# Two-layer forward pass: mLSTM, differential attention and mixture-of-experts blocks

A Trainium2 kernel in raw Bass, and a series of changes to it. Each change is traced through the code, then its result is given.

The kernel programs each engine's queue by hand, with semaphores as the only order between engines. Each of its two layers mixes tokens (mLSTM, then differential attention) and then runs a mixture of 32 experts, whose weights stream through a 12-slot ring loaded by the sync engine. The expert loop has 8 turns of 4 experts and 2 token tiles, so 8 steps a turn and 64 a layer, numbered by `step`. In a step the tensor engine writes gate and up values to bank 4 or 5, scalar applies Silu into `sg_sb`, vector forms the gated product in `a_sb`, the tensor engine transposes it into bank 6 or 7, scalar copies that to `aT`, and the down matmuls add into banks 0 to 3. The slots alternate with `k % 2`, and `gu_mm`, `silu_done`, `a_ready`, `a_T` and `aT_ready` each count one per step.

## The inputs

The reference program's inputs, by name, type and shape:

~~~text
x: float32 [1, 256, 1024]
norm_mix: float32 [2, 1024]
norm_ffn: float32 [2, 1024]
ml_w_in: float32 [1, 1024, 6152]
ml_conv: float32 [1, 4, 2048]
ml_b_i: float32 [1, 4]
ml_b_f: float32 [1, 4]
ml_norm: float32 [1, 2048]
ml_w_out: float32 [1, 2048, 1024]
da_w_in: float32 [1, 1024, 3072]
da_lq1: float32 [1, 64]
da_lk1: float32 [1, 64]
da_lq2: float32 [1, 64]
da_lk2: float32 [1, 64]
da_norm: float32 [1, 128]
da_w_out: float32 [1, 1024, 1024]
moe_w_group: float32 [2, 1024, 4]
moe_b_group: float32 [2, 4]
moe_w_expert: float32 [2, 1024, 32]
moe_b_expert: float32 [2, 32]
moe_w_gu: float32 [2, 32, 1024, 512]
moe_w_down: float32 [2, 32, 256, 1024]
final_norm: float32 [1024]
~~~

## The kernel

This version passes the check below. Parts that the changes do not touch are left out, as marked.

~~~python
import math
from contextlib import ExitStack
import concourse.bass as bass
from concourse import mybir
F32 = mybir.dt.float32
ALU = mybir.AluOpType
ACT = mybir.ActivationFunctionType
AX_X = mybir.AxisListType.X
P = 128
D = 1024
T = 256
NT = T // P
DC = D // P
EPS = 1e-6
HM = 4
DQK = 256
DV = 512
QC = 2 * HM * DQK // P
VM = HM * DV
VC = VM // P
TAPS = 4
HA = 8
DH = 64
DVA = 128
DA_EPS = 1e-5
G = 4
EG = 8
E = G * EG
F = D // 4
LOGITS = G + E
BIG = 1e30
LAMBDA_INIT = 0.8 - 0.6 * math.exp(-0.3 * 1)
UNIT = 2048
RING = 12
UE = 3
EB = RING // UE
TURNS = E // EB
U_ML_IN = 24
U_ML_OUT = 8
U_MOE = UE * E
U_DA_IN = 12
U_DA_OUT = 4
# ... lines 43 to 47 left out
U_ALL = U0_MOE1 + U_MOE
C_CONV = 0
C_MLN = TAPS * QC
C_DAN = C_MLN + VC
N_COLS = C_DAN + 1
def program(nc, x, norm_mix, norm_ffn, ml_w_in, ml_conv, ml_b_i, ml_b_f, ml_norm, ml_w_out,
# ... lines 54 to 56 left out
    with ExitStack() as ctx:
        def sb(name, shape, dt=F32):
            return ctx.enter_context(nc.sbuf_tensor(name, shape, dt))
        def sem(name):
            return ctx.enter_context(nc.semaphore(name))
# ... lines 62 to 103 left out
        ps = ctx.enter_context(nc.psum_tensor("ps", [P, 8, 512], F32))
# ... lines 105 to 160 left out
        silu_done = sem("silu_done")
        a_ready = sem("a_ready")
        a_T = sem("a_T")
        aT_ready = sem("aT_ready")
        moe_mm = sem("moe_mm")
        down_mm = sem("down_mm")
# ... lines 167 to 183 left out
        def unit(u):
            return ring[:, u % RING, :]
        def unit_is_there(eng, u):
            eng.wait_ge(unit_loaded[u % RING], 16 * (u // RING + 1))
        block = ctx.enter_context(nc.Block())
        @block.sync
        def _(sp):
            def load(u, src, shape):
                if u >= RING:
                    sp.wait_ge(unit_used, u - RING + 1)
                dst = unit(u).rearrange("p (c n) -> p c n", c=shape)
                sp.dma_start(dst, src).then_inc(unit_loaded[u % RING], 16)
            def load_in(u0, w, blocks):
                for nb in range(blocks):
                    for k in range(2):
                        load(u0 + 2 * nb + k, w[:, 4 * k:4 * k + 4, nb * 512:(nb + 1) * 512], 4)
            def load_out(u0, w, units):
                for k in range(units):
                    load(u0 + k, w[:, 2 * k:2 * k + 2, :], 2)
            def load_moe(u0, layer):
                gu = moe_w_gu[layer].rearrange("e (p c) f -> e p c f", c=DC)
                dn = moe_w_down[layer].rearrange("e (p c) n -> e p c n", c=2)
                with sp.Fori(0, TURNS) as turn:
                    for j in range(EB):
                        for k in range(UE):
                            u = u0 + UE * j + k
                            e = bass.ds(turn * EB + j, 1)
                            src = gu[e, :, 4 * k:4 * k + 4, :] if k < 2 else dn[e, :, :, :]
                            sp.wait_ge(unit_used, turn * RING + (u - RING + 1))
                            sp.dma_start(unit(u).rearrange("p (c n) -> p c n", c=src.shape[2]),
                                         src.rearrange("e p c f -> (e p) c f")
# ... lines 215 to 231 left out
            def done(ins):
                steps[0] += 1
                ins.then_inc(pool_step, 1)
                pool.wait_ge(pool_step, steps[0])
# ... lines 236 to 253 left out
        def _(act):
# ... lines 255 to 270 left out
            def norm(n):
                for i in range(NT):
                    if n == 0:
                        act.wait_ge(x_loaded, 16 * NT)
                    else:
                        act.wait_ge(res_done, 4 * n)
                    nc.scalar.activation(xn[:, i, :], xres[:, i, :], ACT.Square,
                                         accum_out=st[:, i:i + 1]).then_inc(squares, 1)
                act.wait_ge(ms_ready, n + 1)
                nc.scalar.activation(st[:, 4:4 + NT], st[:, 2:2 + NT], ACT.Sqrt).then_inc(root_ready, 1)
            def evac_T(n, g_col):
                for b in range(0, DC // 2, 2):
                    act.wait_ge(xn_T, 4 * n + b + 1)
                    for c in (2 * b, 2 * b + 1):
                        nc.scalar.mul(xT[:, c, :], ps[:, 4 + b, c % 2 * T:(c % 2 + 1) * T], g_col[:, c:c + 1]).then_inc(xT_act, 1)
            norm(0)
            act.wait_ge(consts_loaded, CONSTS)
            evac_T(0, g_mix[:, 0, :])
            act.wait_ge(gate_pre, 1)
            nc.scalar.activation(gr[:, 2, :], gr[:, 1, :], ACT.Exp, scale=-1.0).then_inc(act_step, 1)
            act.wait_ge(act_step, 1)
            nc.scalar.activation(gr[:, 3, :], gr[:, 2, :], ACT.Ln, bias=1.0).then_inc(gate_exp, 1)
            act.wait_ge(gate_rows, 1)
            nc.scalar.activation(gr[:, 7, :], gr[:, 6, :], ACT.Exp, scale=-1.0).then_inc(gate_emt, 1)
            for c in range(QC):
                act.wait_ge(conv_done, c + 1)
                nc.scalar.activation(qkT[:, c, :], conv_u[:, c % 2, :], ACT.Silu).then_inc(qk_ready, 1)
            for hb in range(HM):
                for i in range(NT):
                    act.wait_ge(vo_mm, 2 * hb + i + 1)
                    nc.scalar.copy(v_sb[:, i, hb * DV:(hb + 1) * DV], ps[:, (2 * hb + i) % 8, :]).then_inc(vo_read, 1)
            for hb in range(HM):
                for i in range(NT):
                    act.wait_ge(vo_mm, 8 + 2 * hb + i + 1)
                    nc.scalar.activation(og[:, i, hb * DV:(hb + 1) * DV], ps[:, (2 * hb + i) % 8, :],
                                         ACT.Sigmoid).then_inc(vo_read, 1)
            act.wait_ge(gate_cols, 1)
            for h in range(HM):
                act.wait_ge(dm_ready, h + 1)
                nc.scalar.activation(wT[:, h % 2, 0:256], wT[:, h % 2, 0:256], ACT.Exp, bias=gc[:, 0, h:h + 1]).then_inc(wt_ready, 1)
                nc.scalar.activation(wT[:, h % 2, 256:384], wT[:, h % 2, 256:384], ACT.Exp, bias=gc[:, 1, h:h + 1]).then_inc(wt_ready, 1)
                for i in range(NT):
                    k = 2 * h + i
                    act.wait_ge(h_ready, k + 1)
                    nc.scalar.activation(xn[:, i, 0:DV], work[:, i, :], ACT.Square,
                                         accum_out=st[:, 8 + i:9 + i]).then_inc(hsq, 1)
                act.wait_ge(hms, h + 1)
                nc.scalar.activation(st[:, 12:14], st[:, 10:12], ACT.Sqrt).then_inc(hroot, 1)
            for b in range(0, VC // 2, 2):
                act.wait_ge(y_T, b + 1)
                for c in (2 * b, 2 * b + 1):
                    nc.scalar.mul(yT[:, c, :], ps[:, 4 + b % 4, c % 2 * T:(c % 2 + 1) * T], par[:, C_MLN + c:C_MLN + c + 1]).then_inc(yT_act, 1)
            def moe(layer):
                n = 2 * layer + 1
                norm(n)
                evac_T(n, g_ffn[:, layer, :])
                act.wait_ge(gneg, layer + 1)
                for i in range(NT):
                    nc.scalar.activation(rt[:, 0, i, 0:G], lg[:, i, 0:G], ACT.Exp, bias=st[:, 18 + i:19 + i],
                                         accum_out=st[:, 20 + i:21 + i]).then_inc(gsum, 1)
                act.wait_ge(ediff, layer + 1)
                nc.scalar.activation(st[:, 28:30], st[:, 26:28], ACT.Exp).then_inc(eexp, 1)
                with act.Fori(0, TURNS) as turn:
                    for j in range(EB):
                        for i in range(NT):
                            k = 2 * j + i
                            step = turn * (2 * EB) + (layer * 2 * E + k)
                            act.wait_ge(gu_mm, step + 1)
                            if layer or k >= 2:
                                act.wait_ge(a_ready, step - 1)
                            else:
                                act.wait_ge(a_ready, turn * (2 * EB))
                            nc.scalar.activation(sg_sb[:, k % 2, :], ps[:, 4 + k % 2, 0:F], ACT.Silu).then_inc(silu_done, 1)
                            act.wait_ge(a_T, step + 1)
                            nc.scalar.copy(aT[:, k % 2, :, :], ps[:, 6 + k % 2, 0:2 * P].rearrange("p (c t) -> p c t", c=2)).then_inc(aT_ready, 1)
            moe(0)
            act.wait_ge(lam_p, 2)
            nc.scalar.activation(lam_s[:, 2:4], lam_s[:, 0:2], ACT.Exp).then_inc(lam_e, 1)
            norm(2)
            evac_T(2, g_mix[:, 1, :])
            for c in range(QC):
                act.wait_ge(qk_mm, QC + c + 1)
                nc.scalar.copy(qkT[:, c, :], ps[:, c % 8, 0:T]).then_inc(qk_ready, 1)
            for hb in range(2):
                for i in range(NT):
                    act.wait_ge(vo_mm, 16 + 2 * hb + i + 1)
                    nc.scalar.copy(vA[:, i, hb * 512:(hb + 1) * 512], ps[:, (2 * hb + i) % 8, :]).then_inc(vo_read, 1)
            for h in range(HA):
                for i in range(NT):
                    s = 2 * h + i
                    kn = P * (i + 1)
                    act.wait_ge(asc_max, s + 1)
                    for c in range(2):
                        nc.scalar.activation(work[:, s % 2, c * T:c * T + kn], work[:, s % 2, c * T:c * T + kn], ACT.Exp,
                                             bias=st[:, 32 + 2 * (s % 2) + c:33 + 2 * (s % 2) + c], scale=DH ** -0.5,
                                             accum_out=st[:, 36 + 2 * (s % 2) + c:37 + 2 * (s % 2) + c]).then_inc(aex, 1)
                act.wait_ge(aw_T, h + 1)
                nc.scalar.copy(sT[:, h % 2, :], ps[:, 4 + h % 2, 0:384]).then_inc(awT_ready, 1)
                act.wait_ge(apv, h + 1)
                for i in range(NT):
                    nc.scalar.activation(conv_u[:, 0, 0:DVA], ps[:, 6 + h % 2, i * P:(i + 1) * P], ACT.Square,
                                         accum_out=st[:, 40 + HA * i + h:41 + HA * i + h]).then_inc(act_step, 1)
                    act.wait_ge(act_step, 1 + 2 * h + i + 1)
                nc.scalar.copy(og[:, 0:2, h * DVA:(h + 1) * DVA], ps[:, 6 + h % 2, 0:2 * P].rearrange("p (i v) -> p i v", i=2)).then_inc(apv_read, 1)
            act.wait_ge(hms, HM + 1)
            nc.scalar.activation(st[:, 40:56], st[:, 40:56], ACT.Sqrt).then_inc(hroot, 1)
            for b in range(0, HA // 2, 2):
                act.wait_ge(y_T, VC // 2 + b + 1)
                for c in (2 * b, 2 * b + 1):
                    nc.scalar.mul(yT[:, c, :], ps[:, 4 + b % 4, c % 2 * T:(c % 2 + 1) * T], lam_s[:, 6:7]).then_inc(yT_act, 1)
            moe(1)
            norm(4)
        @block.vector
        def _(dve):
            steps = [0]
            def done(ins):
                steps[0] += 1
                ins.then_inc(dve_step, 1)
                dve.wait_ge(dve_step, steps[0])
            def norm(n):
                dve.wait_ge(squares, NT * (n + 1))
                nc.vector.tensor_scalar(st[:, 2:4], st[:, 0:2], 1.0 / D, EPS, ALU.mult, ALU.add).then_inc(ms_ready, 1)
                dve.wait_ge(root_ready, n + 1)
                done(nc.vector.reciprocal(st[:, 6:8], st[:, 4:6]))
                for i in range(NT):
                    if n < 4:
                        nc.vector.tensor_scalar(xn[:, i, :], xres[:, i, :], st[:, 6 + i:7 + i], None, ALU.mult).then_inc(xn_ready, 1)
                    else:
                        nc.vector.scalar_tensor_tensor(out=xn[:, i, :], in0=xres[:, i, :], scalar=st[:, 6 + i:7 + i],
                                                       in1=g_fin[:], op0=ALU.mult, op1=ALU.mult).then_inc(out_ready, 1)
            def evac_T(n, g_col):
                for b in range(1, DC // 2, 2):
                    dve.wait_ge(xn_T, 4 * n + b + 1)
                    for c in (2 * b, 2 * b + 1):
                        nc.vector.tensor_scalar(xT[:, c, :], ps[:, 4 + b, c % 2 * T:(c % 2 + 1) * T], g_col[:, c:c + 1], None,
                                                ALU.mult).then_inc(xT_dve, 1)
            def residual(n, signal, count):
                dve.wait_ge(signal, count)
                for i in range(NT):
                    for half in range(2):
                        sl = xres[:, i, half * 512:(half + 1) * 512]
                        nc.vector.tensor_tensor(sl, sl, ps[:, 2 * i + half, :], ALU.add).then_inc(res_done, 1)
# ... lines 413 to 433 left out
            for c in range(QC):
# ... lines 435 to 439 left out
                for tap in range(TAPS - 1, -1, -1):
# ... lines 441 to 447 left out
                    if lag < TAPS - 1:
                        done(ins)
                    else:
                        ins.then_inc(conv_done, 1)
            dve.wait_ge(gate_cols_mm, 1)
# ... lines 453 to 455 left out
            for h in range(HM):
                b = h % 2
                R = ps[:, h // 2, (h % 2) * T:(h % 2 + 1) * T]
# ... lines 459 to 492 left out
                for c in (2 * b, 2 * b + 1):
                    nc.vector.tensor_scalar(yT[:, c, :], ps[:, 4 + b % 4, c % 2 * T:(c % 2 + 1) * T],
                                            par[:, C_MLN + c:C_MLN + c + 1], None, ALU.mult).then_inc(yT_dve, 1)
            residual(0, mix_mm, 1)
            def moe(layer):
                n = 2 * layer + 1
                norm(n)
                evac_T(n, g_ffn[:, layer, :])
                dve.wait_ge(log_mm, layer + 1)
                done(nc.vector.tensor_tensor(lg[:], ps[:, 4, 0:NT * LOGITS].rearrange("p (i k) -> p i k", i=NT),
                                             b_rout[:, layer, :, :], ALU.add))
                gl = lg[:, :, 0:G]
                done(nc.vector.tensor_reduce(st[:, 16:18], gl, AX_X, ALU.max))
                nc.vector.tensor_scalar(st[:, 18:20], st[:, 16:18], -1.0, None, ALU.mult).then_inc(gneg, 1)
                def first_max(dst, vals, mx, k, tmp):
                    done(nc.vector.tensor_tensor(tmp, vals, mx.rearrange("p (i o) -> p i o", o=1).to_broadcast([P, NT, k]), ALU.is_equal))
                    done(nc.vector.tensor_tensor(tmp, tmp, rank_w[:, E - k:E].rearrange("p (o k) -> p o k", o=1).to_broadcast([P, NT, k]), ALU.mult))
                    done(nc.vector.tensor_reduce(st[:, 22:24], tmp, AX_X, ALU.max))
                    done(nc.vector.tensor_tensor(dst, tmp, st[:, 22:24].rearrange("p (i o) -> p i o", o=1).to_broadcast([P, NT, k]), ALU.is_equal))
                ghot = rt[:, 1, :, 0:G]
                first_max(ghot, gl, st[:, 16:18], G, rt[:, 1, :, G:2 * G])
                done(nc.vector.tensor_scalar(rt[:, 1, :, 8:8 + G], ghot, 1.0, BIG, ALU.subtract, ALU.mult))
                m32 = rt[:, 2, :, :]
                for i in range(NT):
                    done(nc.vector.tensor_tensor(m32[:, i, :].rearrange("p (g e) -> p g e", g=G),
                                                 lg[:, i, G:].rearrange("p (g e) -> p g e", g=G),
                                                 rt[:, 1, i, 8:8 + G].rearrange("p (g o) -> p g o", o=1).to_broadcast([P, G, EG]), ALU.add))
                done(nc.vector.tensor_reduce(st[:, 24:26], m32, AX_X, ALU.max))
                first_max(rt[:, 3, :, :], m32, st[:, 24:26], E, rt[:, 5, :, :])
                done(nc.vector.scalar_tensor_tensor(out=m32, in0=rt[:, 3, :, :], scalar=-2 * BIG, in1=m32, op0=ALU.mult, op1=ALU.add))
                done(nc.vector.tensor_reduce(st[:, 30:32], m32, AX_X, ALU.max))
                first_max(rt[:, 4, :, :], m32, st[:, 30:32], E, rt[:, 5, :, :])
                nc.vector.tensor_tensor(st[:, 26:28], st[:, 30:32], st[:, 24:26], ALU.subtract).then_inc(ediff, 1)
                dve.wait_ge(eexp, layer + 1)
                dve.wait_ge(gsum, 2 * layer + 2)
                done(nc.vector.tensor_scalar(st[:, 24:26], st[:, 28:30], 1.0, None, ALU.add))
                done(nc.vector.tensor_tensor(st[:, 24:26], st[:, 24:26], st[:, 20:22], ALU.mult))
                done(nc.vector.reciprocal(st[:, 16:18], st[:, 24:26]))
                done(nc.vector.tensor_tensor(st[:, 30:32], st[:, 16:18], st[:, 28:30], ALU.mult))
                for i in range(NT):
                    done(nc.vector.tensor_scalar(rt[:, 5, i, :], rt[:, 3, i, :], st[:, 16 + i:17 + i], None, ALU.mult))
                    ins = nc.vector.scalar_tensor_tensor(out=gate[:, i, :], in0=rt[:, 4, i, :], scalar=st[:, 30 + i:31 + i],
                                                         in1=rt[:, 5, i, :], op0=ALU.mult, op1=ALU.add)
                    ins.then_inc(gate_ready, 1)
                nc.vector.memset(ps[:, 0:4, :], 0.0).then_inc(acc_zero, 1)
                dve.wait_ge(gate_ready, 2 * layer + 2)
                with dve.Fori(0, TURNS) as turn:
                    for j in range(EB):
                        for i in range(NT):
                            k = 2 * j + i
                            step = turn * (2 * EB) + (layer * 2 * E + k)
                            dve.wait_ge(silu_done, step + 1)
                            if layer or k >= 2:
                                dve.wait_ge(a_T, step - 1)
                            else:
                                dve.wait_ge(a_T, turn * (2 * EB))
                            nc.vector.scalar_tensor_tensor(out=a_sb[:, k % 2, :], in0=sg_sb[:, k % 2, :],
                                                           scalar=gate[:, i, bass.ds(turn * EB + j, 1)],
                                                           in1=ps[:, 4 + k % 2, F:2 * F],
                                                           op0=ALU.mult, op1=ALU.mult).then_inc(a_ready, 1)
                residual(n, moe_mm, layer + 1)
            moe(0)
            for n in range(2):
                nc.vector.tensor_tensor_reduce(out=work[:, 0, n * DH:(n + 1) * DH], in0=lam_in[:, 2 * n, :], in1=lam_in[:, 2 * n + 1, :],
                                               scale=1.0, scalar=0.0, op0=ALU.mult, op1=ALU.add,
                                               accum_out=lam_s[:, n:n + 1]).then_inc(lam_p, 1)
            dve.wait_ge(lam_e, 1)
            done(nc.vector.tensor_tensor(lam_s[:, 4:5], lam_s[:, 3:4], lam_s[:, 2:3], ALU.subtract))
            done(nc.vector.tensor_scalar(lam_s[:, 5:6], lam_s[:, 4:5], -LAMBDA_INIT, None, ALU.add))
            done(nc.vector.tensor_scalar(lam_s[:, 6:7], par[:, C_DAN:C_DAN + 1], 1.0 - LAMBDA_INIT, None, ALU.mult))
            norm(2)
            evac_T(2, g_mix[:, 1, :])
            for h in range(HA):
                for i in range(NT):
                    s = 2 * h + i
                    kn = P * (i + 1)
                    b = s % 2
                    sc = work[:, b, :].rearrange("p (c k) -> p c k", c=2)
                    dve.wait_ge(asc_mm, s + 1)
                    for c in range(2):
                        nc.vector.tensor_tensor(sc[:, c, 0:kn], ps[:, 2 * b + c, 0:kn], neg_qk[:, T - kn:T], ALU.add).then_inc(asc_masked, 1)
                    dve.wait_ge(asc_masked, 2 * s + 2)
                    done(nc.vector.tensor_reduce(st[:, 8:10], sc[:, :, 0:kn], AX_X, ALU.max))
                    nc.vector.tensor_scalar(st[:, 32 + 2 * b:34 + 2 * b], st[:, 8:10], -DH ** -0.5, None, ALU.mult).then_inc(asc_max, 1)
                    dve.wait_ge(aex, 2 * s + 2)
                    done(nc.vector.reciprocal(st[:, 10:12], st[:, 36 + 2 * b:38 + 2 * b]))
                    done(nc.vector.tensor_scalar(st[:, 12:13], st[:, 11:12], lam_s[:, 5:6], None, ALU.mult))
                    done(nc.vector.tensor_scalar(sc[:, 0, 0:kn], sc[:, 0, 0:kn], st[:, 10:11], None, ALU.mult))
                    if s >= 2:
                        dve.wait_ge(aw_T, h)
                    nc.vector.scalar_tensor_tensor(out=wT[:, i, 0:kn], in0=sc[:, 1, 0:kn], scalar=st[:, 12:13], in1=sc[:, 0, 0:kn],
                                                   op0=ALU.mult, op1=ALU.add).then_inc(aw_ready, 1)
                    dve.wait_ge(aw_ready, s + 1)
            dve.wait_ge(apv_read, HA)
            nc.vector.tensor_scalar(st[:, 40:56], st[:, 40:56], 1.0 / DVA, DA_EPS, ALU.mult, ALU.add).then_inc(hms, 1)
            dve.wait_ge(hroot, HM + 1)
            done(nc.vector.reciprocal(st[:, 40:56], st[:, 40:56]))
            for i in range(NT):
                o = og[:, i, 0:HA * DVA].rearrange("p (h v) -> p h v", h=HA)
                r = st[:, 40 + HA * i:40 + HA * (i + 1)].rearrange("p (h o) -> p h o", o=1).to_broadcast([P, HA, DVA])
                nc.vector.tensor_tensor(o, o, r, ALU.mult).then_inc(y_ready, 1)
            for b in range(1, HA // 2, 2):
                dve.wait_ge(y_T, VC // 2 + b + 1)
                for c in (2 * b, 2 * b + 1):
                    nc.vector.tensor_scalar(yT[:, c, :], ps[:, 4 + b % 4, c % 2 * T:(c % 2 + 1) * T], lam_s[:, 6:7], None,
                                            ALU.mult).then_inc(yT_dve, 1)
            residual(2, mix_mm, 2)
            moe(1)
            norm(4)
        @block.tensor
        def _(pe):
            pe.wait_ge(tables_made, 1)
            pe.wait_ge(par_loaded, 48)
            pe.transpose(ps[:, 0, 0:N_COLS], par_rows[:], ident[0:N_COLS, 0:N_COLS]).then_inc(par_T, 1)
            def input_T(n):
                if n:
                    pe.wait_ge(res_done, 4 * n)
                for c in range(DC):
                    for i in range(NT):
                        if c == 0:
                            pe.wait_ge(xn_ready, NT * n + i + 1)
                        col = (c % 2) * T + i * P
                        mm = pe.transpose(ps[:, 4 + c // 2, col:col + P], xn[:, i, c:D:DC], ident[:])
                    if c % 2:
                        mm.then_inc(xn_T, 1)
                pe.wait_ge(xT_act, 4 * (n + 1))
                pe.wait_ge(xT_dve, 4 * (n + 1))
            def block_w(u0, nb, c):
                u = u0 + 2 * nb + c // 4
                unit_is_there(pe, u)
                return unit(u)[:, (c % 4) * 512:(c % 4 + 1) * 512]
            def project_T(u0, read, base, k):
                for nb in range(QC // 4):
                    if nb >= 2:
                        pe.wait_ge(read, base + 4 * (nb - 1))
                    for c in range(DC):
                        w = block_w(u0, nb, c)
                        for cc in range(4):
                            mm = pe.matmul(ps[:, (nb % 2) * 4 + cc, 0:T], w[:, cc * P:(cc + 1) * P], xT[:, c, :],
                                           start=(c == 0), stop=(c == DC - 1))
                            if c == DC - 1:
                                mm.then_inc(qk_mm, 1)
                        if c % 4 == 3:
                            free_unit(mm, c == DC - 1)
            used = [0]
            def free_unit(mm, has_signal):
                if has_signal:
                    pe.wait_ge(qk_mm, used_qk())
                    pe.sem_inc(unit_used, 1)
                else:
                    mm.then_inc(unit_used, 1)
            def used_qk():
                used[0] += 4
                return used[0]
            def project(u0, nb0, blocks, first, waits):
                for b in range(blocks):
# ... lines 649 to 658 left out
                    pe.wait_ge(vo_mm, first + 2 * b + 2)
                    pe.sem_inc(unit_used, 1)
            def output(u0, chunks, T0, n):
                for c in range(chunks):
                    if c % 2 == 0 and c >= 8:
                        pe.wait_ge(yT_dve if c // 2 % 2 else yT_act, T0 + 2 * ((c // 2 - 4) // 2 + 1))
                    for i in range(NT):
                        col = (c % 2) * T + i * P
# ... lines 667 to 669 left out
                for c in range(chunks):
                    u = u0 + c // 2
                    unit_is_there(pe, u)
                    pe.wait_ge(yT_dve if c // 2 % 2 else yT_act, T0 + 2 * (c // 4) + c % 2 + 1)
                    for i in range(NT):
                        for half in range(2):
# ... lines 676 to 680 left out
                pe.wait_ge(unit_used, u0 + chunks // 2)
                pe.sem_inc(mix_mm, 1)
            pe.wait_ge(consts_loaded, CONSTS)
            input_T(0)
# ... lines 685 to 690 left out
            pe.wait_ge(gates_read, 2)
            project_T(0, conv_done, 0, 0)
            def v_waits(b):
                pe.wait_ge(conv_done, 12 if b < 2 else 16)
            project(0, 4, 4, 0, v_waits)
            project(0, 8, 4, 8, lambda b: pe.wait_ge(vo_read, 2 * b + 2))
            pe.wait_ge(vo_read, 16)
            pe.wait_ge(gate_rows, 1)
            pe.wait_ge(gate_emt, 1)
            for i in range(NT):
                for k, row in enumerate((5, 7)):
                    mm = pe.transpose(ps[:, 7, (2 * i + k) * HM:(2 * i + k + 1) * HM], gr[:, row, i * P:(i + 1) * P], ident[0:HM, 0:HM])
            mm.then_inc(gate_cols_mm, 1)
            for h in range(HM):
                mm = pe.matmul(ps[:, h // 2, (h % 2) * T:(h % 2 + 1) * T], head_sel[:, h, :], gr[:, 1, :], start=True, stop=True)
            mm.then_inc(rows_bcast, 1)
            pe.wait_ge(gate_cols, 1)
            pe.wait_ge(qk_ready, QC)
            for h in range(HM):
                b = h % 2
                if h >= 2:
                    pe.wait_ge(h_ready, 2 * h - 2)
                for s in range(2):
                    for c in range(2):
                        q, k = qkT[:, 2 * h + c, s * P:T], qkT[:, QC // 2 + 2 * h + c, s * P:(s + 1) * P]
                        mm = pe.matmul(ps[:, 2 + b, s * T:s * T + T - s * P], k, q, start=(c == 0), stop=(c == 1))
                mm.then_inc(sc_mm, 1)
                pe.wait_ge(s_ready, h + 1)
                for i in range(NT):
                    for s in range(i + 1):
                        lhs = sT[:, b, (i + s) * P:(i + s + 1) * P]
                        pe.matmul(ps[:, 2 + b, 384 + i:385 + i], lhs, ones[:, 0:1], start=(s == 0), stop=(s == i))
                for i in range(NT):
                    for s in range(i + 1):
                        lhs = sT[:, b, (i + s) * P:(i + s + 1) * P]
                        mm = pe.matmul(ps[:, 4 + 2 * b + i, :], lhs, v_sb[:, s, h * DV:(h + 1) * DV], start=(s == 0), stop=(s == i))
                    mm.then_inc(pv_mm, 1)
            pe.wait_ge(y_ready, 2 * HM)
            output(U0_ML_OUT, VC, 0, 0)
            def moe(layer, u0):
                input_T(2 * layer + 1)
                for i in range(NT):
                    for c in range(DC):
                        mm = pe.matmul(ps[:, 4, i * LOGITS:(i + 1) * LOGITS], xT[:, c, i * P:(i + 1) * P], w_rout[:, layer, c, :],
                                       start=(c == 0), stop=(c == DC - 1))
                mm.then_inc(log_mm, 1)
                pe.wait_ge(acc_zero, layer + 1)
                with pe.Fori(0, TURNS) as turn:
                    for j in range(EB):
                        for i in range(NT):
                            k = 2 * j + i
                            step = turn * (2 * EB) + (layer * 2 * E + k)
                            if layer or k >= 2:
                                pe.wait_ge(a_ready, step - 1)
                            else:
                                pe.wait_ge(a_ready, turn * (2 * EB))
                            for c in range(DC):
                                u = u0 + UE * j + c // 4
                                if i == 0 and c % 4 == 0:
                                    pe.wait_ge(unit_loaded[u % RING], turn * 16 + 16 * (u // RING + 1))
                                mm = pe.matmul(ps[:, 4 + k % 2, :], xT[:, c, i * P:(i + 1) * P],
                                               unit(u)[:, (c % 4) * 512:(c % 4 + 1) * 512], start=(c == 0), stop=(c == DC - 1))
                            mm.then_inc(gu_mm, 1)
                        pe.wait_ge(gu_mm, turn * (2 * EB) + (layer * 2 * E + 2 * j + 2))
                        pe.sem_inc(unit_used, 2)
                        for i in range(NT):
                            k = 2 * j + i
                            step = turn * (2 * EB) + (layer * 2 * E + k)
                            u = u0 + UE * j + 2
                            pe.wait_ge(a_ready, step + 1)
                            if layer or k >= 2:
                                pe.wait_ge(aT_ready, step - 1)
                            else:
                                pe.wait_ge(aT_ready, turn * (2 * EB))
                            for c in range(2):
                                mm = pe.transpose(ps[:, 6 + k % 2, c * P:(c + 1) * P], a_sb[:, k % 2, c:F:2], ident[:])
                            mm.then_inc(a_T, 1)
                            if i == 0:
                                pe.wait_ge(unit_loaded[u % RING], turn * 16 + 16 * (u // RING + 1))
                            pe.wait_ge(aT_ready, step + 1)
                            for c in range(2):
                                for half in range(2):
                                    mm = pe.matmul(ps[:, 2 * i + half, :], aT[:, k % 2, c, :],
                                                   unit(u)[:, c * D + half * 512:c * D + (half + 1) * 512],
                                                   start=False, stop=False, skip_group_check=True)
                        mm.then_inc(unit_used, 1)
                pe.wait_ge(unit_used, u0 + U_MOE)
                pe.sem_inc(moe_mm, 1)
            moe(0, U0_MOE0)
            input_T(2)
            project_T(U0_DA_IN, qk_ready, QC, 1)
            project(U0_DA_IN, 4, 2, 16, lambda b: pe.wait_ge(qk_ready, QC + 12))
            pe.wait_ge(qk_ready, 2 * QC)
            pe.wait_ge(vo_read, 20)
            def a_scores(s):
                h, i = s // 2, s % 2
                if s >= 2:
                    pe.wait_ge(asc_masked, 2 * s - 2)
                for c in range(2):
                    mm = pe.matmul(ps[:, 2 * (s % 2) + c, 0:P * (i + 1)], qkT[c * DH:(c + 1) * DH, h, i * P:(i + 1) * P],
                                   qkT[c * DH:(c + 1) * DH, HA + h, 0:P * (i + 1)], start=True, stop=True)
                mm.then_inc(asc_mm, 1)
            for s in range(2):
                a_scores(s)
            for h in range(HA):
                if h + 1 < HA:
                    for i in range(NT):
                        a_scores(2 * h + 2 + i)
                pe.wait_ge(aw_ready, 2 * h + 2)
                if h >= 2:
                    pe.wait_ge(awT_ready, h - 1)
                for n, (i, k) in enumerate(((0, 0), (1, 0), (1, 1))):
                    mm = pe.transpose(ps[:, 4 + h % 2, n * P:(n + 1) * P], wT[:, i, k * P:(k + 1) * P], ident[:])
                mm.then_inc(aw_T, 1)
                pe.wait_ge(awT_ready, h + 1)
                if h >= 2:
                    pe.wait_ge(apv_read, h - 1)
                for i in range(NT):
                    for s in range(i + 1):
                        mm = pe.matmul(ps[:, 6 + h % 2, i * P:(i + 1) * P], sT[:, h % 2, (i + s) * P:(i + s + 1) * P],
                                       vA[:, s, h * DVA:(h + 1) * DVA], start=(s == 0), stop=(s == i))
                mm.then_inc(apv, 1)
            pe.wait_ge(y_ready, 2 * HM + 2)
            output(U0_DA_OUT, HA, VC // 2, 2)
            moe(1, U0_MOE1)
CONSTS = 16 * (6 + 2 * 6 + 4)
_INS = ['x', 'norm_mix', 'norm_ffn', 'ml_w_in', 'ml_conv', 'ml_b_i', 'ml_b_f', 'ml_norm', 'ml_w_out',
        'da_w_in', 'da_lq1', 'da_lk1', 'da_lq2', 'da_lk2', 'da_norm', 'da_w_out',
        'moe_w_group', 'moe_b_group', 'moe_w_expert', 'moe_b_expert', 'moe_w_gu', 'moe_w_down', 'final_norm']
def kernel(**inputs):
    import numpy as _np
    import concourse.bacc as _bacc
    from concourse.bass_utils import run_bass_kernel_spmd as _run
    nc = _bacc.Bacc("TRN2", target_bir_lowering=False, num_devices=1)
    arrays, args = {}, []
    for name in _INS:
        a = _np.ascontiguousarray(inputs[name])
        arrays[f"in_{name}_dram"] = a
        args.append(nc.dram_tensor(f"in_{name}_dram", a.shape, mybir.dt.from_np(a.dtype), kind="ExternalInput").ap())
    args.append(nc.dram_tensor("out_0_dram", (1, T, D), F32, kind="ExternalOutput").ap())
    program(nc, *args)
# ... lines 832 to 834 left out
~~~

## The check

Each version is built for the chip and then run in the instruction-level simulator with its race detector on. The run must end, and the outputs must be finite and agree with the reference within bounds. A version can fail by a data race (a PSUM bank conflict among them), a semaphore race, a deadlock, NaN or inf, wrong values, a read of memory that it has not written, or a refusal by the build. The simulator fills memory that was never written with NaN and refuses most reads of bytes that still belong to an earlier tile.

## Change 1, to the kernel above

~~~diff
--- before.py
+++ after.py
@@ -336,13 +336,11 @@
                             k = 2 * j + i
                             step = turn * (2 * EB) + (layer * 2 * E + k)
                             act.wait_ge(gu_mm, step + 1)
-                            if layer or k >= 2:
-                                act.wait_ge(a_ready, step - 1)
-                            else:
-                                act.wait_ge(a_ready, turn * (2 * EB))
+                            act.wait_ge(a_ready, step + 1)
                             nc.scalar.activation(sg_sb[:, k % 2, :], ps[:, 4 + k % 2, 0:F], ACT.Silu).then_inc(silu_done, 1)
-                            act.wait_ge(a_T, step + 1)
+                            act.wait_ge(a_T, step + 3)
                             nc.scalar.copy(aT[:, k % 2, :, :], ps[:, 6 + k % 2, 0:2 * P].rearrange("p (c t) -> p c t", c=2)).then_inc(aT_ready, 1)
+            act.sem_inc(aT_ready, 2)
             moe(0)
             act.wait_ge(lam_p, 2)
             nc.scalar.activation(lam_s[:, 2:4], lam_s[:, 0:2], ACT.Exp).then_inc(lam_e, 1)
@@ -542,15 +540,13 @@
                             k = 2 * j + i
                             step = turn * (2 * EB) + (layer * 2 * E + k)
                             dve.wait_ge(silu_done, step + 1)
-                            if layer or k >= 2:
-                                dve.wait_ge(a_T, step - 1)
-                            else:
-                                dve.wait_ge(a_T, turn * (2 * EB))
+                            dve.wait_ge(a_T, step + 1)
                             nc.vector.scalar_tensor_tensor(out=a_sb[:, k % 2, :], in0=sg_sb[:, k % 2, :],
                                                            scalar=gate[:, i, bass.ds(turn * EB + j, 1)],
                                                            in1=ps[:, 4 + k % 2, F:2 * F],
                                                            op0=ALU.mult, op1=ALU.mult).then_inc(a_ready, 1)
                 residual(n, moe_mm, layer + 1)
+            dve.sem_inc(a_ready, 2)
             moe(0)
             for n in range(2):
                 nc.vector.tensor_tensor_reduce(out=work[:, 0, n * DH:(n + 1) * DH], in0=lam_in[:, 2 * n, :], in1=lam_in[:, 2 * n + 1, :],
@@ -740,10 +736,7 @@
                         for i in range(NT):
                             k = 2 * j + i
                             step = turn * (2 * EB) + (layer * 2 * E + k)
-                            if layer or k >= 2:
-                                pe.wait_ge(a_ready, step - 1)
-                            else:
-                                pe.wait_ge(a_ready, turn * (2 * EB))
+                            pe.wait_ge(a_ready, step + 1)
                             for c in range(DC):
                                 u = u0 + UE * j + c // 4
                                 if i == 0 and c % 4 == 0:
@@ -757,17 +750,14 @@
                             k = 2 * j + i
                             step = turn * (2 * EB) + (layer * 2 * E + k)
                             u = u0 + UE * j + 2
-                            pe.wait_ge(a_ready, step + 1)
-                            if layer or k >= 2:
-                                pe.wait_ge(aT_ready, step - 1)
-                            else:
-                                pe.wait_ge(aT_ready, turn * (2 * EB))
+                            pe.wait_ge(a_ready, step + 3)
+                            pe.wait_ge(aT_ready, step + 1)
                             for c in range(2):
                                 mm = pe.transpose(ps[:, 6 + k % 2, c * P:(c + 1) * P], a_sb[:, k % 2, c:F:2], ident[:])
                             mm.then_inc(a_T, 1)
                             if i == 0:
                                 pe.wait_ge(unit_loaded[u % RING], turn * 16 + 16 * (u // RING + 1))
-                            pe.wait_ge(aT_ready, step + 1)
+                            pe.wait_ge(aT_ready, step + 3)
                             for c in range(2):
                                 for half in range(2):
                                     mm = pe.matmul(ps[:, 2 * i + half, :], aT[:, k % 2, c, :],
@@ -776,6 +766,7 @@
                         mm.then_inc(unit_used, 1)
                 pe.wait_ge(unit_used, u0 + U_MOE)
                 pe.sem_inc(moe_mm, 1)
+            pe.sem_inc(a_T, 2)
             moe(0, U0_MOE0)
             input_T(2)
             project_T(U0_DA_IN, qk_ready, QC, 1)
~~~

The change credits `a_T`, `a_ready` and `aT_ready` with 2 before `moe(0)` and replaces the conditional waits on them with unconditional thresholds offset by that credit. Two things are to be checked: whether every wait on the three semaphores, in both layers, still names the step its buffer needs, and whether the first two steps of layer 0 can start on the credit alone.

Each step adds 1 to `a_ready` (vector's product), `a_T` (last transpose) and `aT_ready` (scalar's copy). With 2 added in front, `step + 1` demands `step - 1` real increments, so step `step - 2` is finished; `step + 3` demands `step + 1`, so this step is finished. The `step + 1` waits guard reuse of banks 4 and 5, `sg_sb`, `a_sb`, and banks 6 and 7. The `step + 3` waits guard the contents of `a_sb`, banks 6 and 7, and `aT`.

A turn has 8 steps and a layer 64, both even, so step `step - 2` used the same slot. Reuse of `aT` rests on tensor order: the down matmuls of two steps earlier precede the transposes counted in `a_T`, and the Trainium skill ("TensorE: Matmul & The Clock Gate") has matmuls complete in program order. Layer 1 opens asking 65, and layer 0 leaves 66.

Steps 0 and 1 ask 1 and 2 of the reuse waits. Each credit stands before `moe(0)` on the engine that later increments that semaphore, so 2 is there. The `step + 3` waits then ask 3 and 4, which the first two real increments supply.

Verdict: it passes the check.

Result: the version passed the check.

## Change 2, on top of change 1

~~~diff
--- before.py
+++ after.py
@@ -736,7 +736,10 @@
                         for i in range(NT):
                             k = 2 * j + i
                             step = turn * (2 * EB) + (layer * 2 * E + k)
-                            pe.wait_ge(a_ready, step + 1)
+                            if layer or k >= 2:
+                                pe.wait_ge(a_ready, step - 1)
+                            else:
+                                pe.wait_ge(a_ready, turn * (2 * EB))
                             for c in range(DC):
                                 u = u0 + UE * j + c // 4
                                 if i == 0 and c % 4 == 0:
~~~

The change restores the earlier conditional `a_ready` thresholds on the wait before the gate-up matmuls, while the credit of 2 on `a_ready` stays. Two things are to be checked: whether vector and scalar have finished reading `ps[:, 4 + k % 2, :]` before the tensor engine overwrites that bank, and whether the same holds where `turn` advances and `k` starts again at 0.

Bank `4 + k % 2` is read by scalar's Silu and by vector's product. The product waits `dve.wait_ge(silu_done, step + 1)`, so an increment of `a_ready` covers both reads. With the credit, the restored `step - 1` counts only `step - 3` products, two short of what the bank needs. The tensor queue has a stronger wait, though: gate-up of an even step s follows the transposes of step s - 1, which passed `pe.wait_ge(a_ready, step + 3)`, here s + 2. That is the credit plus s products, through step s - 1. Steps s and s + 1 overwrite banks last read at s - 2 and s - 1, both covered.

At the end of turn t, `k` is 7 and the transposes have waited for 8t + 10, the credit plus 8(t + 1) products. The next turn's `else` asks 8(t + 1), already reached, and the same wait covers both banks. In layer 0's first turn the `else` asks 0; earlier readers of banks 4 and 5 are ordered by `xT_act`, `xT_dve` and `acc_zero`. Layer 1 opens behind those three too. Every restored threshold is lower, so none can block.

Verdict: it passes the check.

Result: the version passed the check.

## Change 3, to the kernel above

~~~diff
--- before.py
+++ after.py
@@ -551,6 +551,7 @@
                                                            in1=ps[:, 4 + k % 2, F:2 * F],
                                                            op0=ALU.mult, op1=ALU.mult).then_inc(a_ready, 1)
                 residual(n, moe_mm, layer + 1)
+            dve.sem_inc(a_ready, 2)
             moe(0)
             for n in range(2):
                 nc.vector.tensor_tensor_reduce(out=work[:, 0, n * DH:(n + 1) * DH], in0=lam_in[:, 2 * n, :], in1=lam_in[:, 2 * n + 1, :],
~~~

The change adds 2 to `a_ready` from the vector engine before `moe(0)` and leaves all waits on `a_ready` as they were. Two things are to be checked: whether the transposes read `a_sb[:, k % 2, :]` only after vector has written it for this step, and whether the scalar engine rewrites `sg_sb[:, k % 2, :]` only after vector has read its earlier contents.

Vector adds 1 to `a_ready` when its product is in `a_sb[:, k % 2, :]`, and the transposes wait on `pe.wait_ge(a_ready, step + 1)`. With 2 added before `moe(0)`, step 0 asks for 1 and finds 2 with no product made. The other waits the tensor engine passes there are `aT_ready` at 0, `gu_mm` at 2, which counts its own matmuls, `unit_loaded`, which counts the sync engine's loads, and `acc_zero`, which covers vector only through the memset ahead of the loop. No wait puts vector's write of `a_sb[:, 0, :]` before the transposes of step 0 that read it, so the two race.

For `sg_sb`, scalar at step 2 waits for `a_ready` at 1, which the credit alone meets, while step 0's product is what must have read slot 0. The transposes of step 1 ask only 2, so the tensor engine's progress brings no proof of that product either. This second fault comes later: step 2's Silu needs `gu_mm` at 3, and those matmuls are queued behind step 0's transposes. The race on `a_sb` is met first.

Verdict: it fails with a data race.

Result: the version failed with a data race.

~~~text
RaceCondition: Single-core race (core 0)
READ(a_sb) without proper synchronization with prior op WRITE(a_sb) which is DVE instruction #209, but this READ is only synchronized with DVE instructions through #208.
Prior Instruction I-1378 : DVE TensorScalarPtr out=[dt.float32@a_sb_set:[[512, 128], [1, 256]]] in=[dt.float32@sg_sb_set:[[512, 128], [1, 256]], dt.float32@gate_set:R[DVE_tmp_1383][[64, 128], [1, 1]], dt.float32@ps_set+2304:[[4096, 128], [1, 256]]] op0=AluOpType.mult reverse0=False op1=AluOpType.mult reverse1=False apply_transpose=False is_tensor_scalar_addr=False is_scalar_tensor_tensor=True is_tensor_tensor_scan=False negate_second_output=False  update:S[a_ready]++1
[cut]
~~~

## Change 4, on top of change 1

~~~diff
--- before.py
+++ after.py
@@ -757,7 +757,7 @@
                             mm.then_inc(a_T, 1)
                             if i == 0:
                                 pe.wait_ge(unit_loaded[u % RING], turn * 16 + 16 * (u // RING + 1))
-                            pe.wait_ge(aT_ready, step + 3)
+                            pe.wait_ge(aT_ready, step + 1)
                             for c in range(2):
                                 for half in range(2):
                                     mm = pe.matmul(ps[:, 2 * i + half, :], aT[:, k % 2, c, :],
~~~

The change lowers the `aT_ready` threshold before the down matmuls from `step + 3` to `step + 1`, while the credit of 2 on `aT_ready` stays. Two things are to be checked: whether the scalar copy of this step has filled `aT[:, k % 2, :, :]` before the matmuls read it, and whether the next transposes into `ps[:, 6 + k % 2, :]` follow the copy that reads that bank.

Scalar's copy of a step fills `aT[:, k % 2, :, :]` after `act.wait_ge(a_T, step + 3)`, and then adds 1 to `aT_ready`. The down matmuls read that slot after `pe.wait_ge(aT_ready, step + 1)`. Scalar put 2 on the semaphore before `moe(0)`, so at step 0 the wait asks 1 and finds 2 with no copy made. Scalar, at the same step, needs `a_T` at 3, which is the credit plus step 0's own transposes.

So the completion of those transposes releases the copy, while the tensor engine has nothing left to wait for but its weights. Its down matmuls read `aT[:, 0, :, :]` while scalar writes it. Scalar's write is ordered only after the transposes, not against the matmuls queued behind them: they can read a slot not yet filled, and the write lands among their reads.

The next transposes into the same bank 6 or 7 come two steps later behind their own `aT_ready` at `step + 1`. That counts `step - 1` real copies, so the copy that reads the bank is finished. This place holds; the race on `aT` at step 0 decides.

Verdict: it fails with a data race.

Result: the version failed with a data race.

~~~text
RaceCondition: Single-core race (core 0)
WRITE(aT) without proper synchronization with prior op READ(aT) which is PE instruction #485, but this WRITE is only synchronized with PE instructions through #483.
Prior Instruction I-2676 :  PE Matmult out=[dt.float32@ps_set+512:[[4096, 128], [1, 512]]] in=[dt.float32@ring_set+20992:[[24576, 128], [1, 512]], dt.float32@aT_set:[[512, 128], [1, 128]]] start_tensor_calc=False stop_tensor_calc=False tile_size=(128, 128) tile_position=(0, 0) 
Current Instruction I-610 : ACT TensorCopy wait:S[a_T]>=R[Activation_tmp_607] out=[dt.float32@aT_set:[[512, 128], [1, 256]]] in=[dt.float32@ps_set+3072:[[4096, 128], [1, 256]]]  update:S[aT_ready]++1
~~~

## Change 5, on top of change 1

~~~diff
--- before.py
+++ after.py
@@ -750,8 +750,11 @@
                             k = 2 * j + i
                             step = turn * (2 * EB) + (layer * 2 * E + k)
                             u = u0 + UE * j + 2
-                            pe.wait_ge(a_ready, step + 3)
-                            pe.wait_ge(aT_ready, step + 1)
+                            pe.wait_ge(a_ready, step + 1)
+                            if layer or k >= 2:
+                                pe.wait_ge(aT_ready, step - 1)
+                            else:
+                                pe.wait_ge(aT_ready, turn * (2 * EB))
                             for c in range(2):
                                 mm = pe.transpose(ps[:, 6 + k % 2, c * P:(c + 1) * P], a_sb[:, k % 2, c:F:2], ident[:])
                             mm.then_inc(a_T, 1)
~~~

The change restores the uncredited `a_ready` and `aT_ready` thresholds before the transposes, while the credits of 2 stay. Two things are to be checked: whether the scalar copy of two steps earlier has read `ps[:, 6 + k % 2, 0:2 * P]` before the transposes overwrite it, and whether vector has written `a_sb[:, k % 2, :]` for this step before they read it.

Outside the `else` of layer 0, which asks `turn * (2 * EB)`, the restored `aT_ready` threshold before the transposes is `step - 1`, which with the credit counts `step - 3` copies. The tensor queue already holds a stronger wait: the down matmuls of the preceding step passed `pe.wait_ge(aT_ready, step + 3)`. For transposes of step s that was s + 2, the credit plus s copies, through step s - 1. The copy of step s - 2, the last reader of bank `6 + k % 2`, is among them. Steps 0 and 1 have no earlier copy, and `xT_act` and `xT_dve` order the readers of what `input_T` put there. This place holds.

For `a_sb`, vector adds 1 to `a_ready` per product, and the transposes now wait for `step + 1`. At step 0 that asks 1, and vector's credit has already made it 2. The gate-up waits of steps 0 and 1 ask 1 and 2, also met by the credit, `gu_mm` counts the tensor engine's own matmuls, and `acc_zero` covers vector only through its memset. No wait requires the first product, so the transposes read `a_sb[:, 0, :]` unordered against vector's write of it: a data race.

Verdict: it fails with a data race.

Result: the version failed with a data race.

~~~text
RaceCondition: Single-core race (core 0)
READ(a_sb) without proper synchronization with prior op WRITE(a_sb) which is DVE instruction #209, but this READ is only synchronized with DVE instructions through #208.
Prior Instruction I-1383 : DVE TensorScalarPtr out=[dt.float32@a_sb_set:[[512, 128], [1, 256]]] in=[dt.float32@sg_sb_set:[[512, 128], [1, 256]], dt.float32@gate_set:R[DVE_tmp_1388][[64, 128], [1, 1]], dt.float32@ps_set+2304:[[4096, 128], [1, 256]]] op0=AluOpType.mult reverse0=False op1=AluOpType.mult reverse1=False apply_transpose=False is_tensor_scalar_addr=False is_scalar_tensor_tensor=True is_tensor_tensor_scan=False negate_second_output=False  update:S[a_ready]++1
[cut]
~~~
